# A change to a kernel

A Trainium2 kernel in Tile. Each change is traced through the code before it is run; then its result is given, and at the end why.

## The inputs

From the reference program:

~~~python
D_MODEL = 1024
BATCH = 1
SEQ = 512
DEPTH = 2
HEAD_DIM = 64
ROT_DIM = HEAD_DIM // 4
ROPE_THETA = 500000.0
EPS = 1e-6
Q_BLOCK = 128
A_HEADS = 4
IDX_HEADS = 8
IDX_DIM = 64
INDEX_TOPK = 256
B_HEADS = 4
MOBA_BLOCK = 256
MOBA_TOPK = 3
MOBA_Q_CHUNK = 16
C_HEADS = 4
C_VDIM = 2 * HEAD_DIM
D_FF = 2816
WIDTH_A = A_HEADS * HEAD_DIM
WIDTH_B = B_HEADS * HEAD_DIM
WIDTH_C = C_HEADS * C_VDIM
MIX_WIDTH = WIDTH_A + WIDTH_B + WIDTH_C
IN_SPLITS = (A_HEADS * HEAD_DIM, HEAD_DIM, HEAD_DIM, IDX_HEADS * IDX_DIM, IDX_DIM, IDX_HEADS,
             B_HEADS * HEAD_DIM, B_HEADS * HEAD_DIM, B_HEADS * HEAD_DIM,
             C_HEADS * 2 * HEAD_DIM, C_HEADS * 2 * HEAD_DIM, C_HEADS * C_VDIM,
             D_MODEL, D_MODEL, D_MODEL)
IN_WIDTH = sum(IN_SPLITS)
kernel_name = 'hybrid_dsa_moba_diffattn_macaron'
_drawn_inputs = setup_inputs
def setup_inputs(seed: int = 0) -> dict:
    key = jax.random.key(seed)
    ks = jax.random.split(key, 14)
    x = jax.random.normal(ks[0], (BATCH, SEQ, D_MODEL), jnp.float32)
    offset = jax.random.randint(ks[1], (BATCH, 1), 0, 4096, dtype=jnp.int32)
    positions = (offset + jnp.arange(SEQ, dtype=jnp.int32)[None, :]).astype(jnp.int32)
    norm_g = 1.0 + 0.02 * jax.random.normal(ks[2], (DEPTH, 3, D_MODEL), jnp.float32)
    w_in = jax.random.normal(ks[3], (DEPTH, D_MODEL, IN_WIDTH), jnp.float32) * D_MODEL ** -0.5
    qk_norm_g = 1.0 + 0.02 * jax.random.normal(ks[4], (DEPTH, 6, HEAD_DIM), jnp.float32)
    lambda_params = 0.1 * jax.random.normal(ks[5], (DEPTH, 4, HEAD_DIM), jnp.float32)
    diff_subln_g = 1.0 + 0.02 * jax.random.normal(ks[6], (DEPTH, C_VDIM), jnp.float32)
    w_branch = jnp.concatenate([
        jax.random.normal(ks[7], (DEPTH, WIDTH_A, D_MODEL), jnp.float32) * WIDTH_A ** -0.5,
        jax.random.normal(ks[8], (DEPTH, WIDTH_B, D_MODEL), jnp.float32) * WIDTH_B ** -0.5,
        jax.random.normal(ks[9], (DEPTH, WIDTH_C, D_MODEL), jnp.float32) * WIDTH_C ** -0.5], axis=1)
    w_out = jax.random.normal(ks[10], (DEPTH, D_MODEL, D_MODEL), jnp.float32) * D_MODEL ** -0.5
    ffn_w_gate = jax.random.normal(ks[11], (DEPTH, 2, D_MODEL, D_FF), jnp.float32) * D_MODEL ** -0.5
    ffn_w_up = jax.random.normal(ks[12], (DEPTH, 2, D_MODEL, D_FF), jnp.float32) * D_MODEL ** -0.5
    ffn_w_down = jax.random.normal(ks[13], (DEPTH, 2, D_FF, D_MODEL), jnp.float32) * D_FF ** -0.5
    return {'x': x, 'positions': positions, 'norm_g': norm_g, 'w_in': w_in, 'qk_norm_g': qk_norm_g,
            'lambda_params': lambda_params, 'diff_subln_g': diff_subln_g, 'w_branch': w_branch,
            'w_out': w_out, 'ffn_w_gate': ffn_w_gate, 'ffn_w_up': ffn_w_up, 'ffn_w_down': ffn_w_down}
def setup_inputs(seed=0):
    import zlib
    import numpy as np
    out = dict(_drawn_inputs(seed))
    spreads = {}
    factors = {'qk_norm_g': 3.599, 'diff_subln_g': 4.379}
    for name, (base, spread) in spreads.items():
        noise = np.random.default_rng([zlib.crc32(name.encode()), seed]).standard_normal(out[name].shape)
        drawn = base * np.exp(spread * noise) if base else spread * noise
        out[name] = __import__('jax').numpy.asarray(drawn.astype(out[name].dtype))
    for name, factor in factors.items():
        out[name] = (out[name] * factor).astype(out[name].dtype)
    return out
~~~

## The kernel

This version passes the check below. Parts that the changes do not touch are left out, as marked.

~~~python
import itertools
import math
from collections import deque
from contextlib import ExitStack, contextmanager, nullcontext
import numpy as np
import concourse.bass as bass
import concourse.tile as tile
from concourse import mybir
from concourse.masks import make_identity
from concourse._compat import with_exitstack
F32 = mybir.dt.float32
F32R = mybir.dt.float32r
BF16 = mybir.dt.bfloat16
I32 = mybir.dt.int32
AF = mybir.ActivationFunctionType
ALU = mybir.AluOpType
AX = mybir.AxisListType
P = 128
T = 512
NT = T // P
D = 1024
KD = D // P
DFF = 2816
NF = DFF // P
DEPTH = 2
HD = 64
EPS = 1e-6
TOPK = 128
NEG = -1e30
TAKEN = -3e38
WCOLS = 1024
SLOTS = 52
# ... lines 33 to 35 left out
PT = 3
ST = 2
RAW = 4
QL = 4
HL = 4
BANKS = {"mm": 2, "sc": 3, "tr": 3}
WARM = 9
RATE = 1
PICKS = 0.36
LAG_I, LAG_N = 4, 7
LAG_S, LAG_H = 4, 3
LAG_T, LAG_C, LAG_V = 3, 5, 2
AHEAD = 4
FF_PARTS = [4, 4, 4, 4, 6]
PLAIN = 4
H2 = T // 2
Q4 = KD // 2
INV_FREQ = [float.fromhex(h) for h in (
    "0x1.0000000000000p+0", "0x1.8d275e0000000p-3", "0x1.3411900000000p-5", "0x1.ddee9c0000000p-8",
    "0x1.72ba440000000p-10", "0x1.1f91f00000000p-12", "0x1.be21880000000p-15", "0x1.5a0f4e0000000p-17")]
_SPLITS = [256, 64, 64, 512, 64, 8, 256, 256, 256, 512, 512, 512, 1024, 1024, 1024]
_OFF = np.cumsum([0] + _SPLITS)
QA, KA, VA, QI, KI, WI, QB, KB, VB, QC, KC, VC, GA, GB, GC = [
    np.arange(_OFF[i], _OFF[i + 1]) for i in range(15)]
GROUPS = {
# ... lines 61 to 69 left out
def trunk_kernel(ctx, tc, xt_in, pos_in, ng_in, wgu, wdn, wgrp, wgate, wbr_s, wbr_c, wo, qkg_in, lam_in, subg_in, out):
    nc = tc.nc
    V, S, G, PE = nc.vector, nc.scalar, nc.gpsimd, nc.tensor
    const = ctx.enter_context(tc.tile_pool(name="const", bufs=1))
    big = ctx.enter_context(tc.tile_pool(name="big", bufs=1))
    wp = ctx.enter_context(tc.tile_pool(name="wp", bufs=1))
    tmp = ctx.enter_context(tc.tile_pool(name="tmp", bufs=2))
    phase = []
    sm = ctx.enter_context(tc.tile_pool(name="sm", bufs=3))
    ps = ctx.enter_context(tc.tile_pool(name="ps", bufs=1, space=bass.MemoryType.PSUM))
    dram = ctx.enter_context(tc.tile_pool(name="dram", bufs=1, space=bass.MemoryType.DRAM))
    _n = [0]
    def nm(s):
        _n[0] += 1
        return f"{s}_{_n[0]}"
    def bank(tag="mm"):
        return ps.tile([P, 512], F32, tag=tag, name=nm(tag), bufs=BANKS[tag])
    def slot(dt=F32, tag="h", cols=512):
        return big.tile([P, cols], dt, tag=tag, name=nm(tag), bufs=SLOTS)
    def temp(tag, dt=F32, cols=512, bufs=2):
        return (phase[-1] if tag in ("p0", "p1", "pt", "e", "u") else tmp).tile([P, cols], dt, tag=tag, name=nm(tag), bufs=bufs)
    zeros = tmp.tile([P, T], BF16, name="zeros", tag="t2", bufs=2)
    V.memset(zeros, 0.0)
    idle = bank("tr")
    for _ in range(WARM):
        PE.matmul(idle, zeros[:, :P], zeros, start=True, stop=True)
    ident = const.tile([P, P], F32, name="ident")
    make_identity(nc, ident)
    ident_r = const.tile([P, P], F32R, name="ident_r")
    V.tensor_copy(ident_r, ident)
    one = const.tile([P, 1], F32, name="one")
    V.memset(one, 1.0)
    ones = const.tile([P, P], F32R, name="ones")
    V.tensor_copy(ones, one.to_broadcast([P, P]))
    mean_col = const.tile([P, 1], F32, name="mean_col")
    V.memset(mean_col, 1.0 / D)
    neghalf = const.tile([P, 16], F32, name="neghalf")
    V.memset(neghalf, -0.5)
    causal = const.tile([P, 512], BF16, name="causal")
# ... lines 109 to 111 left out
    ng = const.tile([P, DEPTH * 3 * KD], F32, name="ng")
    nc.scalar.dma_start(ng, ng_in)
    qkg = const.tile([P, DEPTH * 6, HD], F32, name="qkg")
    subg = const.tile([P, DEPTH], F32, name="subg")
    x = [slot() for _ in range(KD)]
    warm = const.tile([P, 1], F32, name="warm")
    S.activation(warm, mean_col, AF.Silu)
    lam_init = [0.8 - 0.6 * math.exp(-0.3 * l) for l in range(DEPTH)]
    neg_lam = const.tile([P, DEPTH], F32, name="neg_lam")
    rc = const.tile([P, NT, 16], F32, name="rc")
    rs = const.tile([P, NT, 16], F32, name="rs")
    def tables_loads():
        lp = phase[-1].tile([P, DEPTH, 4, HD], F32, name="lp", tag="e", bufs=2)
        posi = const.tile([P, NT], I32, name="posi")
        nc.scalar.dma_start(qkg, bass.AP(tensor=qkg_in.tensor, offset=qkg_in.offset,
                                         ap=[[0, P], [1, DEPTH * 6 * HD]]))
        nc.scalar.dma_start(lp, bass.AP(tensor=lam_in.tensor, offset=lam_in.offset,
                                        ap=[[0, P], [1, DEPTH * 4 * HD]]))
        nc.scalar.dma_start(posi, pos_in)
        nc.scalar.dma_start(subg, subg_in)
        return lp, posi
    def tables(lp, posi):
        V.tensor_scalar(qkg[:, 0::2, :], qkg[:, 0::2, :], HD ** -0.5, None, op0=ALU.mult)
        lprod = tmp.tile([P, DEPTH, 2, HD], F32, name="lprod", tag="t1", bufs=T1)
        for l in range(DEPTH):
            V.tensor_tensor(lprod[:, l], lp[:, l, 0::2, :], lp[:, l, 1::2, :], op=ALU.mult)
        lsum = const.tile([P, DEPTH, 2], F32, name="lsum")
        V.reduce_sum(lsum, lprod, axis=AX.X)
        lexp = const.tile([P, DEPTH, 2], F32, name="lexp")
        S.activation(lexp, lsum, AF.Exp)
        for l in range(DEPTH):
            V.tensor_tensor(neg_lam[:, l:l + 1], lexp[:, l, 1:2], lexp[:, l, 0:1], op=ALU.subtract)
            V.tensor_scalar(neg_lam[:, l:l + 1], neg_lam[:, l:l + 1], -lam_init[l], None, op0=ALU.add)
        posf = const.tile([P, NT, 1], F32, name="posf")
        V.tensor_copy(posf.rearrange("p t o -> p (t o)"), posi)
        invf = const.tile([P, 1, 8], F32, name="invf")
        for i, f in enumerate(INV_FREQ):
            V.memset(invf[:, :, i:i + 1], f)
        ang = const.tile([P, NT, 8], F32, name="ang")
        kk = const.tile([P, NT, 8], F32, name="kk")
        V.tensor_tensor(ang, posf.to_broadcast([P, NT, 8]), invf.to_broadcast([P, NT, 8]), op=ALU.mult)
        magic = 12582912.0
        V.tensor_scalar(kk, ang, 1.0 / (2 * math.pi), magic, op0=ALU.mult, op1=ALU.add)
        V.tensor_scalar(kk, kk, -magic, None, op0=ALU.add)
        c1, c2 = 25 / 4, 17 / 512
        c3 = round((2 * math.pi - c1 - c2) * 2 ** 23) / 2 ** 23
        for c in (c1, c2, c3, 2 * math.pi - c1 - c2 - c3):
            V.scalar_tensor_tensor(ang, kk, -c, ang, op0=ALU.mult, op1=ALU.add)
        V.tensor_scalar(ang, ang, 3.1415925, -3.1415925, op0=ALU.min, op1=ALU.max)
        S.activation(rs[:, :, 8:], ang, AF.Sin)
        V.scalar_tensor_tensor(kk, ang, -1.0, ang, op0=ALU.mult, op1=ALU.max)
        V.tensor_scalar(kk, kk, -1.0, math.pi / 2, op0=ALU.mult, op1=ALU.add)
        S.activation(rc[:, :, :8], kk, AF.Sin)
        V.tensor_copy(rc[:, :, 8:], rc[:, :, :8])
        V.tensor_scalar(rs[:, :, :8], rs[:, :, 8:], -1.0, None, op0=ALU.mult)
    @contextmanager
    def behind(ins):
        traced = nc.cur_bb.bb.instructions
        start = len(traced)
        yield
        for i in nc.cur_bb.bb.instructions[start:]:
            tc.add_manual_dep(i, ins.name,
                              mybir.DependencyInfo(mybir.DependencyClass.NoSync, mybir.DependencyReason.DATA),
                              reason="behind")
    def load_w(src, cols, pieces=1):
        raw = wp.tile([P, WCOLS], F32, tag="raw", name=nm("raw"), bufs=RAW)
        hi = wp.tile([P, WCOLS], F32R, tag="hi", name=nm("hi"), bufs=HL)
        lo = wp.tile([P, WCOLS], F32R, tag="lo", name=nm("lo"), bufs=HL)
        for i in range(pieces):
            sl = slice(i * cols // pieces, (i + 1) * cols // pieces)
            nc.sync.dma_start(raw[:, sl], src[:, sl])
            S.activation(hi[:, sl], raw[:, sl], AF.Copy)
            V.tensor_tensor(lo[:, sl], raw[:, sl], hi[:, sl].bitcast(F32), op=ALU.subtract)
        return hi, lo
    def mm3(o, ah, al, bh, bl, first, last, onto=False):
        PE.matmul(o, ah, bl, start=first, stop=False, skip_group_check=onto)
        PE.matmul(o, ah, bh, start=False, stop=False, skip_group_check=onto)
        last_mm[0] = PE.matmul(o, al, bh, start=False, stop=last, skip_group_check=onto)
        return last_mm[0]
    last_mm = [None]
    class Norm:
        def __init__(self, idx):
            self.idx = idx
            self.h, self.l = {}, {}
            self.ops = {j: [] for j in range(1, 8)}
            self.acc = temp("acc", bufs=1)
            self.squared = 0
            self.stages = [self.mean_square, self.broadcast]
            self.tag = "tr" if idx % 3 == 1 else "mm"
        def gain(self, c):
            return ng[:, self.idx * KD + c:self.idx * KD + c + 1]
        def fold(self, i):
            L, R = slice(0, H2), slice(H2, T)
# ... lines 205 to 223 left out
            for j, pair, sl in ((1, b11, slice(0, H2)), (2, odd, L), (3, odd, R), (5, (ah, al), L), (7, (ah, al), R),
                                (6, (bh, bl), L), (4, (bh, bl), R)):
                self.ops[j].append(tuple(t[:, sl] for t in pair))
        def chunk(self, c, xc, squares=True):
            h, l = slot(F32R), slot(F32R)
            S.activation(h, xc, AF.Copy, scale=self.gain(c))
            V.scalar_tensor_tensor(l, xc, self.gain(c), h.bitcast(F32), op0=ALU.mult, op1=ALU.subtract)
            self.h[c], self.l[c] = h, l
            if squares:
                self.square(xc)
        def square(self, xc):
            if self.squared == 0:
                S.activation(self.acc, xc, AF.Square)
            else:
                sq = temp("t0")
                S.activation(sq, xc, AF.Square)
                V.tensor_tensor(self.acc, self.acc, sq, op=ALU.add)
            self.squared += 1
        def advance(self, mm):
            if self.stages:
                with behind(mm.ins):
                    stage = self.stages.pop(0)
                    stage()
                    if stage == self.mean_square:
                        self.diagonals()
        def mean_square(self):
            p = bank(self.tag)
            for t in range(NT):
                PE.matmul(p[:, t:t + 1], self.acc[:, t * P:(t + 1) * P], mean_col, start=True, stop=True)
            ms = sm.tile([P, NT], F32, name=nm("ms"), tag="ms")
            V.tensor_scalar(ms, p[:, :NT], EPS, None, op0=ALU.add)
            self.rn = sm.tile([P, NT, 1], F32, name=nm("rn"), tag="rn")
            G.tensor_tensor(self.rn.rearrange("p t o -> p (t o)"), ms, neghalf[:, :NT], op=ALU.pow)
        def diagonals(self):
            parts = sm.tile([P, 2, NT, 1], F32R, name=nm("rnp"), tag="rnp", bufs=1)
            V.tensor_copy(parts[:, 0], self.rn)
            V.tensor_tensor(parts[:, 1], self.rn, parts[:, 0].bitcast(F32), op=ALU.subtract)
            self.dg = [tmp.tile([P, T], F32R, tag=tag, name=nm("dg"), bufs=b) for tag, b in (("t1", T1), ("t2", 2))]
            for e, dg in enumerate(self.dg):
                V.tensor_tensor(dg.rearrange("p (t q) -> p t q", t=NT), ident_r[:, None, :].bitcast(F32).to_broadcast([P, NT, P]),
                                parts[:, e].bitcast(F32).to_broadcast([P, NT, P]), op=ALU.mult)
        def broadcast(self):
            pb = bank(self.tag)
            for e, dg in enumerate(self.dg):
                PE.matmul(pb, ones, dg, start=e == 0, stop=e == 1)
            self.rb = temp("rb", bufs=1)
            S.activation(self.rb, pb, AF.Copy)
    class Split:
        def __init__(self, tiles, src):
            self.tiles, self.src = tiles, src
            self.h = self.l = None
        def hi(self):
            self.h, self.l = self.tiles()
            S.activation(self.h, self.src, AF.Copy)
        def lo(self):
            V.tensor_tensor(self.l, self.src, self.h.bitcast(F32), op=ALU.subtract)
        def at(self, i):
            sl = slice(i * P, (i + 1) * P)
            return self.h[:, sl], self.l[:, sl]
    @contextmanager
    def in_order():
        traced = nc.cur_bb.bb.instructions
        start = len(traced)
        yield
        last = {}
        for i in traced[start:]:
            if i.engine in last:
                tc.add_manual_dep(i, last[i.engine].name,
                                  mybir.DependencyInfo(mybir.DependencyClass.NoSync, mybir.DependencyReason.DATA),
                                  reason="in order")
            last[i.engine] = i
    def raw_w():
        return wp.tile([P, WCOLS], F32, tag="raw", name=nm("raw"), bufs=RAW)
    def wide(cols=WCOLS):
        return lambda: tuple(wp.tile([P, WCOLS], F32R, tag=t, name=nm(t), bufs=HL)[:, :cols] for t in ("hi", "lo"))
    def quarter():
        return tuple(phase[-1].tile([P, 512], F32R, tag=t, name=nm(t), bufs=QL) for t in ("qhi", "qlo"))
    def hidden():
        return slot(F32R), slot(F32R)
    L, R = slice(0, H2), slice(H2, T)
    class Plain:
        def __init__(self, n, src, pieces=1):
            self.n = n
            raws = [raw_w(), raw_w()]
            self.g, self.u = (Split(wide(), r) for r in raws)
            for p in range(pieces):
                sl = slice((pieces - 1 - p) * WCOLS // pieces, (pieces - p) * WCOLS // pieces)
                for j, r in enumerate(raws):
                    nc.sync.dma_start(r[:, sl], src[:, j * WCOLS + sl.start:j * WCOLS + sl.stop])
            self.early, self.mid, self.defer, self.rest = [self.g], [], [self.u], []
        def sums(self):
            pass
        def mm(self, to, w, k, order):
            return mm3(to, *w.at(k // 2 + (0 if k % 2 else Q4)), self.n.h[k], self.n.l[k], k == order[0], k == order[-1])
        def banks(self):
            self.pg, self.pu = bank("tr"), bank("sc")
        def parts(self, to, w):
            def part(j):
                for k in (2 * j, 2 * j + 1):
                    self.mm(to, w, k, range(KD))
            return [lambda j=j: part(j) for j in range(4)]
        def first(self):
            self.banks()
            return self.parts(self.pg, self.g)
        def second(self):
            return self.parts(self.pu, self.u)
        def left(self): pass
        def right(self): pass
        def early_u(self): pass
        def late_u(self): pass
        def scaled(self):
            self.e = temp("t0")
            V.tensor_tensor(self.e, self.pg, self.n.rb, op=ALU.mult)
        def silu(self):
            self.s = temp("t1", bufs=T1)
            S.activation(self.s, self.e, AF.Silu)
        def half(self):
            V.tensor_tensor(self.s, self.s, self.n.rb, op=ALU.mult)
            self.hf = temp("t2")
        def done(self):
            V.tensor_tensor(self.hf, self.pu, self.s, op=ALU.mult)
            self.out = Split(hidden, self.hf)
    class Folded(Plain):
        def __init__(self, n, src):
            self.n = n
            ph = phase[-1]
            self.r0 = raw_w()
            self.sa = ph.tile([P, WCOLS], F32, tag="sa", name=nm("sa"), bufs=2)
            a22 = ph.tile([P, 512], F32, tag="a22", name=nm("a22"), bufs=2)
            nc.sync.dma_start(self.sa, src[:, 512:1536])
            nc.sync.dma_start(self.r0, src[:, :WCOLS])
            nc.sync.dma_start(a22, src[:, 1024:1536])
            for j in (1, 0):
                G.dma_start(self.sa[:, j * 512:(j + 1) * 512], src[:, 1536:], accum_op=ALU.add)
            self.a1, self.a22 = Split(wide(), self.r0), Split(quarter, a22)
            self.s31 = Split(wide(), self.sa)
        def sums(self):
            sb = phase[-1].tile([P, WCOLS], F32, tag="sb", name=nm("sb"), bufs=1)
            V.tensor_tensor(sb[:, :512], self.r0[:, 512:], self.sa[:, 512:], op=ALU.add)
            V.tensor_tensor(sb[:, 512:], self.r0[:, :512], sb[:, :512], op=ALU.add)
            self.s2, self.s4 = Split(quarter, sb[:, :512]), Split(quarter, sb[:, 512:])
            self.early, self.mid, self.defer, self.rest = [self.a1], [self.s2], [self.s31, self.s4], [self.a22]
        def product(self, j, to, first):
            w, at = {1: (self.a1, 4), 2: (self.a1, 0), 3: (self.s4, 0), 4: (self.a22, 0), 5: (self.s31, 4),
                     6: (self.s2, 0), 7: (self.s31, 0)}[j]
            for i in range(Q4):
                mm3(to, *w.at(at + i), *self.n.ops[j][i], first and i == 0, i == Q4 - 1, not first)
        def first(self):
            self.q, self.o = bank("sc"), bank("tr")
            ql, o = self.q[:, L], self.o
            return [lambda: self.product(1, ql, True), lambda: self.product(2, o[:, L], True), lambda: self.product(6, ql, False)]
        def second(self):
            ql, o = self.q[:, L], self.o
            return [lambda: self.product(5, o[:, R], True), lambda: self.product(7, ql, False),
                    lambda: self.product(3, o[:, R], False), lambda: self.product(4, ql, False)]
        def left(self):
            self.e = phase[-1].tile([P, T], F32, tag="e", name=nm("e"), bufs=2)
            S.activation(self.e[:, L], self.q[:, L], AF.Copy)
        def right(self):
            S.activation(self.e[:, R], self.q[:, L], AF.Copy)
        def early_u(self):
            self.up = phase[-1].tile([P, H2], F32, tag="u", name=nm("u"), bufs=2)
            S.activation(self.up, self.o[:, R], AF.Copy)
        def late_u(self):
            V.tensor_tensor(self.up, self.q[:, L], self.up, op=ALU.add)
        def scaled(self):
            V.tensor_tensor(self.e, self.e, self.o, op=ALU.add)
            V.tensor_tensor(self.e, self.e, self.n.rb, op=ALU.mult)
        def half(self):
            V.scalar_tensor_tensor(self.s, self.s, -1.0, self.n.rb, op0=ALU.mult, op1=ALU.mult)
            self.hf = temp("t2")
            V.tensor_tensor(self.hf[:, R], self.up, self.s[:, R], op=ALU.mult)
        def done(self):
            V.tensor_tensor(self.hf[:, L], self.q[:, L], self.s[:, L], op=ALU.mult)
            self.out = Split(hidden, self.hf)
    def x_from(src, c):
        nc.sync.dma_start(x[c], src[:, c, :])
        return x[c]
    def ffn(l, half, n, nxt, aside=None, x_src=None):
        with in_order():
            ffn_steps(l, half, n, nxt, aside, x_src)
    def ffn_steps(l, half, n, nxt, aside, x_src):
        ends = np.cumsum(FF_PARTS).tolist()
        starts = [0] + ends[:-1]
        cold = x_src is not None
        chunks = {}
        def load(i):
            if i < NF and i not in chunks:
                chunks[i] = (Plain(n, wgu[l, half, i], 2 if cold and i == 0 else 1) if i < PLAIN
                             else Folded(n, wgu[l, half, i]))
        def down_w(p, ds):
            cols = FF_PARTS[p] * P
            r = raw_w()
            for j, d in enumerate(ds):
                nc.sync.dma_start(r[:, j * cols:(j + 1) * cols], wdn[l, half, d, :, starts[p] * P:ends[p] * P])
            return Split(wide(cols * len(ds)), r[:, :cols * len(ds)])
        def down(o, w, at, p, ks):
            for k in ks:
                c = chunks[starts[p] + k].out
                mm3(o, *w.at(at * FF_PARTS[p] + k), c.h, c.l, k == 0, k == FF_PARTS[p] - 1)
        def residual(o, d):
            V.scalar_tensor_tensor(x[d], o, 0.5, x[d], op0=ALU.mult, op1=ALU.add)
        plan = {starts[p + 1] + 1 + t: (p, (2 * t, 2 * t + 1)) for p in range(len(FF_PARTS) - 1) for t in range(4)}
        downs = {}
        def load_down(i):
            if i in plan:
                downs[i] = down_w(*plan[i])
        pairs = deque(range(Q4))
        known = 1 if cold else 0
        if cold:
            n.chunk(0, x_from(x_src, 0), False)
            load(0)
            for c in (2, 4, 6, 1, 3, 5, 7):
                x_from(x_src, c)
            load(1)
            a = chunks[0]
            for half_, cs in ((slice(512, 1024), (2, 4, 6)), (slice(0, 512), (1, 3, 5, 7))):
                for w in (a.g, a.u):
                    if w.h is None:
                        w.h, w.l = w.tiles()
                    S.activation(w.h[:, half_], w.src[:, half_], AF.Copy)
                    V.tensor_tensor(w.l[:, half_], w.src[:, half_], w.h[:, half_].bitcast(F32), op=ALU.subtract)
                for c in cs:
                    n.chunk(c, x[c], False)
            a.banks()
            order = (0, 2, 4, 6, 1, 3, 5, 7)
            for k in order:
                a.mm(a.pg, a.g, k, order)
                a.mm(a.pu, a.u, k, order)
            chunks[1].g.hi()
            chunks[1].g.lo()
            load(2)
        else:
            load(0)
            load(1)
            chunks[0].g.hi()
            chunks[0].g.lo()
        pending = []
        for i in range(1 if cold else 0, NF + 1):
            a, b, c = chunks.get(i), chunks.get(i - 1), chunks.get(i + 1)
            load(i + 2)
            load_down(i + 1)
            fa = deque(a.first()) if a else deque()
            sb = deque(b.second()) if b and not (cold and i == 1) else deque()
            dn = plan.get(i)
            if i == NF:
                ws = [down_w(len(FF_PARTS) - 1, (d,)) for d in range(2)]
                ws[0].hi()
                ws[0].lo()
                o_tail = bank()
                fa = deque([lambda j=j: down(o_tail, ws[0], 0, len(FF_PARTS) - 1, (2 * j, 2 * j + 1)) for j in range(2)])
            def pe(units):
                if units:
                    units.popleft()()
            def act(chunk, stage):
                if chunk:
                    getattr(chunk, stage)()
            ready = [chunks[j] for j in range(i) if i > known and not hasattr(chunks[j], "s")] if i > known else []
            if a:
                for w in a.defer[:1]:
                    w.hi()
            for o, d in pending:
                residual(o, d)
            pending = []
            if cold and i == 1:
                for k in range(KD):
                    n.square(x[k])
            pe(fa)
            act(a, "left")
            if a:
                for w in a.defer[:1]:
                    w.lo()
                for w in a.defer[1:]:
                    w.hi()
            if i == known + 1:
                n.diagonals()
            pe(sb)
            act(b, "early_u")
            if a:
                for w in a.defer[1:]:
                    w.lo()
            if c:
                c.sums()
            pe(fa)
            if c:
                for w in c.early:
                    w.hi()
                for w in c.early:
                    w.lo()
            pe(sb)
            act(b, "late_u")
            pe(fa)
            act(a, "right")
            for _ in range(2 * (i > 1) if cold else 1):
                if pairs:
                    n.fold(pairs.popleft())
            if a:
                for w in a.rest:
                    w.hi()
            if i == known + 1:
                n.stages.pop(0)()
            pe(sb)
            for r in ready:
                r.scaled()
                if r is not b:
                    r.silu()
                    r.half()
                    r.done()
                    r.out.hi()
                    r.out.lo()
            if i + 1 in downs:
                downs[i + 1].hi()
            if a:
                for w in a.rest:
                    w.lo()
            if b in ready:
                b.silu()
            if i + 1 in downs:
                downs[i + 1].lo()
            os_ = []
            if dn:
                p, ds = dn
                o = bank()
                down(o, downs[i], 0, p, range(FF_PARTS[p]))
                residual(o, ds[0])
            if c:
                for w in c.mid:
                    w.hi()
            if b in ready:
                b.half()
            while fa or sb:
                pe(sb)
                pe(fa)
            if i == known:
                n.stages.pop(0)()
            if b in ready:
                b.done()
                b.out.hi()
            if dn:
                o = bank()
                down(o, downs[i], 1, p, range(FF_PARTS[p]))
                pending.append((o, ds[1]))
            if c:
                for w in c.mid:
                    w.lo()
            if b in ready:
                b.out.lo()
            if cold and i == 2:
                held = tables_loads()
            if cold and i == 3:
                tables(*held)
        p = len(FF_PARTS) - 1
        for d in range(KD):
            if d + 2 < KD:
                ws.append(down_w(p, (d + 2,)))
            if d:
                ws[d].hi()
                ws[d].lo()
            o = bank() if d else o_tail
            down(o, ws[d], 0, p, range(0 if d else 4, FF_PARTS[p]))
            residual(o, d)
            if nxt is None:
                nc.sync.dma_start(out[:, d, :], x[d])
            else:
                nxt.chunk(d, x[d])
            if aside is not None:
                nc.sync.dma_start(aside[:, d, :], x[d])
    def mixer(l, n, nxt, aside):
        goff = {}
        o_ = 0
        for name, cols in GROUPS.items():
            goff[name] = o_
            o_ += KD * len(cols)
        def per_tile(cols):
            n_ = 512 // cols
            tiles = [slot() for _ in range(NT // n_)]
            return lambda t: tiles[t // n_][:, (t % n_) * cols:(t % n_ + 1) * cols]
        def project(name):
            w_cols = len(GROUPS[name])
            kk_ = 2
            ws = []
            for k in range(0, KD, kk_):
                ws.append(load_w(wgrp[l, :, goff[name] + k * w_cols:goff[name] + (k + kk_) * w_cols], kk_ * w_cols))
            for t in range(NT):
                o = bank()
                for k in range(KD):
                    wh, wl = ws[k // kk_]
                    sl = slice((k % kk_) * w_cols, (k % kk_ + 1) * w_cols)
                    xh, xl = n.h[k][:, t * P:(t + 1) * P], n.l[k][:, t * P:(t + 1) * P]
                    PE.matmul(o[:, :w_cols], xl, wh[:, sl], start=k == 0, stop=False)
                    PE.matmul(o[:, :w_cols], xh, wh[:, sl], start=False, stop=False)
                    last_dense[0] = PE.matmul(o[:, :w_cols], xh, wl[:, sl], start=False, stop=k == KD - 1)
                    if k % 2 and k < KD - 1:
                        yield t, None
                yield t, o
        def rope(v, t, nh):
            a = sm.tile([P, 8, 16], F32, name=nm("ra"), tag="ra", bufs=2)
            b = sm.tile([P, 8, 16], F32, name=nm("rb_"), tag="rb_", bufs=2)
            ct = rc[:, t:t + 1, :].to_broadcast([P, nh, 16])
            G.tensor_tensor(a[:, :nh], v[:, :, :16], ct, op=ALU.mult)
            s0 = rs[:, t:t + 1, :8].to_broadcast([P, nh, 8])
            s1 = rs[:, t:t + 1, 8:].to_broadcast([P, nh, 8])
            G.tensor_tensor(b[:, :nh, :8], v[:, :, 8:16], s0, op=ALU.mult)
            G.tensor_tensor(b[:, :nh, 8:], v[:, :, :8], s1, op=ALU.mult)
            G.tensor_tensor(v[:, :, :16], a[:, :nh], b[:, :nh], op=ALU.add)
        def normed(o, t, spec):
# ... lines 630 to 634 left out
            ss = sm.tile([P, 8, 1], F32, name=nm("ss"), tag="ss")
# ... lines 636 to 638 left out
            def scaled():
                V.tensor_tensor(v[:, :nh], v[:, :nh], ss[:, :nh].to_broadcast([P, nh, HD]), op=ALU.mult)
                h0 = 0
                for row, hn in spec:
                    G.tensor_tensor(v[:, h0:h0 + hn], v[:, h0:h0 + hn],
                                    qkg[:, row:row + 1, :].to_broadcast([P, hn, HD]), op=ALU.mult)
                    h0 += hn
                rope(v[:, :nh], t, nh)
# ... lines 647 to 650 left out
        def defer(steps, fn):
            late.append([steps, fn])
        def tick():
            for e in late:
                e[0] -= 1
            due = [e for e in late if e[0] <= 0]
            late[:] = [e for e in late if e[0] > 0]
            with behind(last_dense[0].ins):
                for _, fn in due:
                    fn()
        def to_heads(v, nh, t, dst, lag, done):
            s = phase[-1].tile([P, 8, 2, HD], F32R, tag="st", name=nm("st"), bufs=ST)
            def split():
                S.activation(s[:, :nh, 0, :], v[:, :nh], AF.Copy)
                V.tensor_tensor(s[:, :nh, 1, :], v[:, :nh], s[:, :nh, 0, :].bitcast(F32), op=ALU.subtract)
                defer(LAG_H, turn)
            def turn():
                ps_ = [bank("tr") for _ in range(0, nh, 4)]
                for h in range(nh):
                    PE.transpose(ps_[h // 4][:, h % 4 * P:(h % 4 + 1) * P].bitcast(F32R),
                                 s[:, h].rearrange("p a d -> p (a d)"), ident_r)
                for h in sorted(range(nh), key=lambda h: (h % 4, h)):
                    nc.any.tensor_copy(dst[h][:, t * P:(t + 1) * P], ps_[h // 4][:, h % 4 * P:(h % 4 + 1) * P])
                done[0] += 1
            defer(lag, split)
        def swapped(src):
            d = slot(F32R)
            nc.sync.dma_start(d[:HD, :].bitcast(F32), src[HD:, :].bitcast(F32))
            nc.sync.dma_start(d[HD:, :].bitcast(F32), src[:HD, :].bitcast(F32))
            return d
        def scores(q, k1, k2, i):
            o = bank("sc")[:, :(i + 1) * P]
            ql = q[:, i * P:(i + 1) * P]
            PE.matmul(o, ql, k2[:, :(i + 1) * P], start=True, stop=False)
            PE.matmul(o, ql, k1[:, :(i + 1) * P], start=False, stop=True)
            return o
        def softmax_parts(q, k1, k2, i, mask, tag):
            o = scores(q, k1, k2, i)
            w = (i + 1) * P
            mx = sm.tile([P, 1], F32, name=nm("mx"), tag="mx", bufs=4)
            pr = temp(tag, bufs={"p0": P0, "p1": P1}[tag])
            V.tensor_tensor_reduce(out=pr[:, :w], in0=o, in1=mask, scale=-1.0, scalar=-TAKEN,
                                   op0=ALU.add, op1=ALU.min, accum_out=mx)
            den = sm.tile([P, 1], F32, name=nm("den"), tag="den", bufs=4)
            S.activation(pr[:, :w], pr[:, :w], AF.Exp, scale=-1.0, bias=mx, accum_out=den)
            return pr, den
        def turned(pr, i, then, lag):
            w = (i + 1) * P
            def turn():
                p = bank("tr")
                for j in range(i + 1):
                    PE.transpose(p[:, j * P:(j + 1) * P], pr[:, j * P:(j + 1) * P], ident)
                pt = temp("pt", bufs=PT)
                nc.any.tensor_copy(pt[:, :w], p[:, :w])
                then(pt)
            defer(lag, turn)
        def weighted(pr, i, v, then, lag):
            def values(pt):
                o = bank("tr")[:, :P]
                for j in range(i + 1):
                    PE.matmul(o, pt[:, j * P:(j + 1) * P], v(j), start=j == 0, stop=j == i)
                then(o)
            turned(pr, i, lambda pt: defer(LAG_V, lambda: values(pt)), lag)
        def weighted_pair(prs, i, vs, then, lag):
            pts = []
            def values():
                o = bank("tr")[:, :P]
                for j in range(i + 1):
                    for e in range(2):
                        PE.matmul(o[e * HD:(e + 1) * HD], vs[e](j), pts[e][:, j * P:(j + 1) * P], start=j == 0, stop=j == i)
                then(o)
            def collect(pt):
                pts.append(pt)
                if len(pts) == 2:
                    defer(LAG_V, values)
            for pr in prs:
# ... lines 727 to 731 left out
        wi = sm.tile([P, NT, 8], F32, name=nm("wi"), tag="wi", bufs=1)
        va = phase[-1].tile([P, NT, HD], F32, tag="va", name=nm("va"), bufs=1)
        def dense_qi():
            for t, o in project("qi"):
                if o is None:
                    yield True
                    continue
                n.advance(last_dense[0])
                v = temp("t1", bufs=T1).rearrange("p (h d) -> p h d", d=HD)
                S.activation(v, o.rearrange("p (h d) -> p h d", d=HD), AF.Copy, scale=n.rn[:, t, :])
                rope(v, t, 8)
                to_heads(v, 8, t, qis, LAG_I, ready["i"])
                yield True
        def dense_ki():
            for t, o in project("ki"):
                if o is None:
                    yield True
                    continue
                v = temp("t1", bufs=T1).rearrange("p (h d) -> p h d", d=HD)
                S.activation(v[:, 0], o[:, :HD], AF.Copy, scale=n.rn[:, t, :])
                rope(v[:, :1], t, 1)
                to_heads(v, 1, t, kis, LAG_I, ready["i"])
                S.activation(vb(t), o[:, 64:320], AF.Copy, scale=n.rn[:, t, :])
                V.tensor_scalar(wi[:, t, :], o[:, 320:328], n.rn[:, t, :], 512 ** -0.5, op0=ALU.mult, op1=ALU.mult)
                yield True
        ready = {k: [0] for k in ("i", "b", "c0", "c1", "a")}
        def dense_qk(name, rows, qs, ks):
            for t, o in project(name):
                if o is None:
                    yield True
                    continue
                v = normed(o, t, [(base + rows[0], 4), (base + rows[1], 4)])
                to_heads(v, 8, t, qs + ks, LAG_N, ready[name])
                yield True
        def dense_vc():
            for t, o in project("vc"):
                if o is None:
                    yield True
                    continue
                S.activation(vc(t), o, AF.Copy, scale=n.rn[:, t, :])
                yield True
        def dense_a():
            for t, o in project("a"):
                if o is None:
                    yield True
                    continue
                v = normed(o, t, [(base + 0, 4), (base + 1, 1)])
                to_heads(v, 5, t, qa + ka, LAG_N, ready["a"])
                S.activation(va[:, t, :], o[:, 320:384], AF.Copy, scale=n.rn[:, t, :])
                yield True
        units = {"a": 0, "b": 0, "c": 0}
        def causal_mask(i):
            return causal[:, 512 - (i + 1) * P:]
        iscore = []
        masks = [causal_mask(0)]
        def index_scores():
            ki2 = swapped(kis[0])
            for i in range(1, NT):
                w = (i + 1) * P
                acc = slot()
                for h in range(8):
# ... lines 793 to 795 left out
                    V.scalar_tensor_tensor(acc[:, :w], r[:, :w], wi[:, i, h:h + 1],
                                           causal[:, 512 - w:] if h == 0 else acc[:, :w], op0=ALU.mult, op1=ALU.add)
                    yield 1
                iscore.append(acc)
        def choose():
            for i in range(1, NT):
                w = (i + 1) * P
                acc = iscore[i - 1]
                for _ in range(TOPK // 8):
                    m8 = sm.tile([P, 8], F32, name=nm("m8"), tag="m8", bufs=4)
                    V.max(out=m8, in_=acc[:, :w])
                    V.match_replace(out=acc[:, :w], in_to_replace=m8, in_values=acc[:, :w], imm_value=TAKEN)
                    yield True
                mk = phase[-1].tile([P, w], BF16, tag=f"mask{i}", name=nm("mask"), bufs=1)
                V.tensor_scalar(mk, acc[:, :w], -2e38, NEG, op0=ALU.is_gt, op1=ALU.mult)
                masks.append(mk)
        def attend(name, qs, ks, k2s, mask, v, on):
            for pair in range(2):
                heads = 2 * pair, 2 * pair + 1
                if k2s is None:
                    k2 = {h: swapped(ks[h]) for h in heads}
                else:
                    if not k2s:
                        k2s.append(swapped(ks[0]))
                    k2 = {h: k2s[0] for h in heads}
                hi, lo = on[pair]
                for i in range(NT):
                    prs = []
                    for h in heads:
                        pr, den = softmax_parts(qs[h], ks[h], k2[h], i, mask(i), "p0")
                        rd = sm.tile([P, 1], F32, name=nm("rd"), tag="rd", bufs=4)
                        V.reciprocal(rd, den)
                        V.tensor_scalar(pr[:, :(i + 1) * P], pr[:, :(i + 1) * P], rd, None, op0=ALU.mult)
                        prs.append(pr)
                        if h % 2 == 0:
                            yield 2
                    def split(o, hi=hi[:, i * P:(i + 1) * P], lo=lo[:, i * P:(i + 1) * P]):
                        S.activation(hi, o, AF.Copy)
                        V.tensor_tensor(lo, o, hi.bitcast(F32), op=ALU.subtract)
                        units[name] += 2
                    weighted_pair(prs, i, [lambda j, h=h: v(j, h) for h in heads], split, LAG_T)
                    yield 2
        def attend_c(qs, ks, half, on):
            for hh in range(2):
                h = 2 * half + hh
                k2 = [swapped(ks[2 * hh]), swapped(ks[2 * hh + 1])]
                for i in range(NT):
# ... lines 843 to 846 left out
                    f = sm.tile([P, 1], F32, name=nm("f"), tag="f")
                    V.reciprocal(f, d1)
                    V.scalar_tensor_tensor(f, f, neg_lam[:, l:l + 1], d0, op0=ALU.mult, op1=ALU.mult)
                    r0 = sm.tile([P, 1], F32, name=nm("r0"), tag="r0", bufs=8)
# ... lines 851 to 855 left out
        def sub_norm(o, to, r0):
            V.tensor_scalar(to, o, r0, None, op0=ALU.mult)
            sq = temp("t0")
            ss = sm.tile([P, 1], F32, name=nm("css"), tag="css")
            S.activation(sq[:, :P], to, AF.Square, accum_out=ss)
            V.tensor_scalar(ss, ss, 1.0 / P, EPS, op0=ALU.mult, op1=ALU.add)
            G.tensor_tensor(ss, ss, neghalf[:, :1], op=ALU.pow)
            V.tensor_scalar(to, to, ss, 1.0 - lam_init[l], op0=ALU.mult, op1=ALU.mult)
            units["c"] += 1
        def chain(*gens):
            for g in gens:
                yield from g
# ... lines 868 to 874 left out
        def channels(on, scale):
            res = []
            for tl in on:
                p = bank("tr")
                for t in range(NT):
                    PE.transpose(p[:, t * P:(t + 1) * P], tl[:, t * P:(t + 1) * P], ident)
                h, lo = slot(F32R), slot(F32R)
                S.activation(h, p, AF.Copy, scale=scale)
                V.scalar_tensor_tensor(lo, p, scale, h.bitcast(F32), op0=ALU.mult, op1=ALU.subtract)
                res.append((h, lo))
            return res
        m = []
        def gate(b, d, dst):
            w = load_w(wgate[l, d, b], WCOLS)
            o = bank()
            for k in range(KD):
                last_dense[0] = mm3(o, w[0][:, k * P:(k + 1) * P], w[1][:, k * P:(k + 1) * P], n.h[k], n.l[k],
                                    k == 0, k == KD - 1)
                if k % 2 and k < KD - 1:
                    yield True
            V.tensor_tensor(dst, o, n.rb, op=ALU.mult)
            S.activation(dst, dst, AF.Tanh, scale=0.5)
# ... lines 897 to 911 left out
        def gated(b):
            for d in range(KD):
                g = temp("t2")
                yield from gate(b, d, g)
                yield True
                product(b, d, g)
                yield True
        ga = [slot() for _ in range(KD)]
        def gates_ahead(ds):
            for d in ds:
                yield from gate(0, d, ga[d])
                yield True
        wy = {}
        outs = {}
        def finished(b):
            if b not in outs:
                outs[b] = (lambda: on_a, lambda: on_b, lambda: channels(on_c, subg[:, l:l + 1]))[b]()
            return outs[b]
# ... lines 930 to 971 left out
        known = AHEAD
# ... lines 973 to 994 left out
    def stage(name):
        with tc.tile_pool(name=name, bufs=1) as pool:
            phase.append(pool)
            yield
            phase.pop()
    for l in range(DEPTH):
        n1, n2 = Norm(3 * l + 1), Norm(3 * l + 2)
        n3 = Norm(3 * l + 3) if l + 1 < DEPTH else None
        aside = dram.tile([P, KD, T], F32, name=nm("aside"))
# ... lines 1004 to 1036 left out
_ORDER = ["xt", "pos", "ng", "wgu", "wdn", "wgrp", "wgate", "wbr_s", "wbr_c", "wo", "qkg", "lam", "subg"]
def kernel(**inputs):
# ... lines 1039 to 1043 left out
    for name in _ORDER:
        v = np.ascontiguousarray(arrays[name])
        feed[f"in_{name}"] = v
        args.append(nc.dram_tensor(f"in_{name}", v.shape, mybir.dt.from_np(v.dtype), kind="ExternalInput").ap())
    out = nc.dram_tensor("out_xt", (P, KD, T), F32, kind="ExternalOutput").ap()
# ... lines 1049 to 1054 left out
~~~

## The check

Each version is built for the chip and then run in the instruction-level simulator with its race detector on. The run must end, and the outputs must be finite and agree with the reference within bounds. A version can fail by a data race, a semaphore race, a deadlock, NaN or inf, wrong values, a read of memory that it has not written, or a refusal by the build. The simulator fills memory that was never written with NaN and refuses most reads of bytes that still belong to an earlier tile. Tile gives a tile its slot at its first write; tiles of one tag take their slots in the order in which the code first writes them, while other ready work may be reordered; a deadlock over slots is found when the kernel is built.

## Change 1, to the kernel above

~~~diff
--- before.py
+++ after.py
@@ -142,6 +142,7 @@
         for l in range(DEPTH):
             V.tensor_tensor(neg_lam[:, l:l + 1], lexp[:, l, 1:2], lexp[:, l, 0:1], op=ALU.subtract)
             V.tensor_scalar(neg_lam[:, l:l + 1], neg_lam[:, l:l + 1], -lam_init[l], None, op0=ALU.add)
+        yield
         posf = const.tile([P, NT, 1], F32, name="posf")
         V.tensor_copy(posf.rearrange("p t o -> p (t o)"), posi)
         invf = const.tile([P, 1, 8], F32, name="invf")
@@ -153,15 +154,18 @@
         magic = 12582912.0
         V.tensor_scalar(kk, ang, 1.0 / (2 * math.pi), magic, op0=ALU.mult, op1=ALU.add)
         V.tensor_scalar(kk, kk, -magic, None, op0=ALU.add)
+        yield
         c1, c2 = 25 / 4, 17 / 512
         c3 = round((2 * math.pi - c1 - c2) * 2 ** 23) / 2 ** 23
         for c in (c1, c2, c3, 2 * math.pi - c1 - c2 - c3):
             V.scalar_tensor_tensor(ang, kk, -c, ang, op0=ALU.mult, op1=ALU.add)
         V.tensor_scalar(ang, ang, 3.1415925, -3.1415925, op0=ALU.min, op1=ALU.max)
+        yield
         S.activation(rs[:, :, 8:], ang, AF.Sin)
         V.scalar_tensor_tensor(kk, ang, -1.0, ang, op0=ALU.mult, op1=ALU.max)
         V.tensor_scalar(kk, kk, -1.0, math.pi / 2, op0=ALU.mult, op1=ALU.add)
         S.activation(rc[:, :, :8], kk, AF.Sin)
+        yield
         V.tensor_copy(rc[:, :, 8:], rc[:, :, :8])
         V.tensor_scalar(rs[:, :, :8], rs[:, :, 8:], -1.0, None, op0=ALU.mult)
     @contextmanager
@@ -313,6 +317,8 @@
             self.early, self.mid, self.defer, self.rest = [self.g], [], [self.u], []
         def sums(self):
             pass
+        def load_rest(self):
+            pass
         def mm(self, to, w, k, order):
             return mm3(to, *w.at(k // 2 + (0 if k % 2 else Q4)), self.n.h[k], self.n.l[k], k == order[0], k == order[-1])
         def banks(self):
@@ -349,14 +355,16 @@
             ph = phase[-1]
             self.r0 = raw_w()
             self.sa = ph.tile([P, WCOLS], F32, tag="sa", name=nm("sa"), bufs=2)
-            a22 = ph.tile([P, 512], F32, tag="a22", name=nm("a22"), bufs=2)
+            self.src = src
             nc.sync.dma_start(self.sa, src[:, 512:1536])
             nc.sync.dma_start(self.r0, src[:, :WCOLS])
-            nc.sync.dma_start(a22, src[:, 1024:1536])
             for j in (1, 0):
                 G.dma_start(self.sa[:, j * 512:(j + 1) * 512], src[:, 1536:], accum_op=ALU.add)
-            self.a1, self.a22 = Split(wide(), self.r0), Split(quarter, a22)
-            self.s31 = Split(wide(), self.sa)
+            self.a1, self.s31 = Split(wide(), self.r0), Split(wide(), self.sa)
+        def load_rest(self):
+            a22 = phase[-1].tile([P, 512], F32, tag="a22", name=nm("a22"), bufs=2)
+            nc.sync.dma_start(a22, self.src[:, 1024:1536])
+            self.a22 = Split(quarter, a22)
         def sums(self):
             sb = phase[-1].tile([P, WCOLS], F32, tag="sb", name=nm("sb"), bufs=1)
             V.tensor_tensor(sb[:, :512], self.r0[:, 512:], self.sa[:, 512:], op=ALU.add)
@@ -409,7 +417,7 @@
         chunks = {}
         def load(i):
             if i < NF and i not in chunks:
-                chunks[i] = (Plain(n, wgu[l, half, i], 2 if cold and i == 0 else 1) if i < PLAIN
+                chunks[i] = (Plain(n, wgu[l, half, i], 2 if cold and i == 0 else 1) if i < PLAIN + cold
                              else Folded(n, wgu[l, half, i]))
         def down_w(p, ds):
             cols = FF_PARTS[p] * P
@@ -461,17 +469,21 @@
         pending = []
         for i in range(1 if cold else 0, NF + 1):
             a, b, c = chunks.get(i), chunks.get(i - 1), chunks.get(i + 1)
+            load_down(i + 2)
             load(i + 2)
-            load_down(i + 1)
+            if c:
+                c.load_rest()
             fa = deque(a.first()) if a else deque()
             sb = deque(b.second()) if b and not (cold and i == 1) else deque()
             dn = plan.get(i)
+            last = len(FF_PARTS) - 1
             if i == NF:
-                ws = [down_w(len(FF_PARTS) - 1, (d,)) for d in range(2)]
-                ws[0].hi()
-                ws[0].lo()
-                o_tail = bank()
-                fa = deque([lambda j=j: down(o_tail, ws[0], 0, len(FF_PARTS) - 1, (2 * j, 2 * j + 1)) for j in range(2)])
+                ws = [down_w(last, (d,)) for d in range(3)]
+                os_ = [bank(), bank()]
+                for w in ws[:2]:
+                    w.hi()
+                    w.lo()
+                fa = deque([lambda j=j: down(os_[0], ws[0], 0, last, (2 * j, 2 * j + 1)) for j in range(2)])
             def pe(units):
                 if units:
                     units.popleft()()
@@ -540,26 +552,23 @@
                 b.silu()
             if i + 1 in downs:
                 downs[i + 1].lo()
-            os_ = []
+            while fa or sb:
+                pe(sb)
+                pe(fa)
+            if i == known:
+                n.stages.pop(0)()
+            if c:
+                for w in c.mid:
+                    w.hi()
+            if b in ready:
+                b.half()
+                b.done()
+                b.out.hi()
             if dn:
                 p, ds = dn
                 o = bank()
                 down(o, downs[i], 0, p, range(FF_PARTS[p]))
                 residual(o, ds[0])
-            if c:
-                for w in c.mid:
-                    w.hi()
-            if b in ready:
-                b.half()
-            while fa or sb:
-                pe(sb)
-                pe(fa)
-            if i == known:
-                n.stages.pop(0)()
-            if b in ready:
-                b.done()
-                b.out.hi()
-            if dn:
                 o = bank()
                 down(o, downs[i], 1, p, range(FF_PARTS[p]))
                 pending.append((o, ds[1]))
@@ -568,19 +577,20 @@
                     w.lo()
             if b in ready:
                 b.out.lo()
-            if cold and i == 2:
-                held = tables_loads()
-            if cold and i == 3:
-                tables(*held)
-        p = len(FF_PARTS) - 1
+            if cold and i == PLAIN:
+                pieces = tables(*tables_loads())
+            if cold and i > PLAIN + 2:
+                next(pieces, None)
+        down(os_[0], ws[0], 0, last, (4,))
+        down(os_[1], ws[1], 0, last, range(5))
         for d in range(KD):
+            if d + 3 < KD:
+                ws.append(down_w(last, (d + 3,)))
             if d + 2 < KD:
-                ws.append(down_w(p, (d + 2,)))
-            if d:
-                ws[d].hi()
-                ws[d].lo()
-            o = bank() if d else o_tail
-            down(o, ws[d], 0, p, range(0 if d else 4, FF_PARTS[p]))
+                ws[d + 2].hi()
+                ws[d + 2].lo()
+            o = os_[d] if d < 2 else bank()
+            down(o, ws[d], 0, last, range(5 if d < 2 else 0, FF_PARTS[last]))
             residual(o, d)
             if nxt is None:
                 nc.sync.dma_start(out[:, d, :], x[d])
~~~

### Trace

1. The hunks, in order.
   - `tables`: four `yield`s make it a generator of five pieces. It reads `lp`, `posi`, `qkg` and writes `qkg`, `neg_lam`, `rc`, `rs`.
   - `Plain.load_rest`: empty.
   - `Folded`: the `a22` tile and its DMA move from the constructor to `load_rest`. `self.src` is kept.
   - `load`: `PLAIN + cold`, so five Plain chunks when cold.
   - Loop head: `load_down(i + 2)` goes ahead of `load(i + 2)`, and `c.load_rest()` is added. At `i == NF`, three down weights (tag `raw`) and two `mm` banks.
   - Loop tail: the `while` drain and `n.stages` move ahead of `mid.hi`, `half`, `done` and both down products.
   - Tables: loads at `i == PLAIN`, pieces from `i > PLAIN + 2`.
   - Final loop: `ws` is prefetched three ahead, and the first two banks are pre-filled with k = 0..4.

2. Does chunk 4, now Plain when cold, read a weight arrangement meant for Folded? `_layout` is left out, so only the printed consumers speak.
   - Plain takes g from columns 0:1024 and u from 1024:2048, with odd k at blocks 0..3 and even k at 4..7.
   - Folded uses columns 512:1024 for product 1 (`b11`) and 0:512 for product 2 (`odd`), the same halves.
   - The sums are all additions: `A11 + A21`, `A21 + A22`, `A11 + (A21 + A22)`, `A12 + ...`. Solving the output combination for C12 gives T6 = B12 - B11 - B22 and T5 = B11 - B12. So C22 = M1 + M6 + M7 + M5 comes out as minus the u product.
   - `V.scalar_tensor_tensor(self.s, self.s, -1.0, ...)` in Folded's `half` restores the sign.
   - Hence unnegated u serves both classes, and no sign fault follows from the printed lines.

3. Is `self.a22` set before its first reader? `sums` builds `self.rest = [self.a22]`. When cold, chunk 5 is loaded at i=3 and is `c` at i=4. There `c.load_rest()` runs before `c.sums()`. When not cold, chunk 4 is `c` at i=3. At i=21, `chunks.get(22)` is None and `if c:` skips it. Closed.

4. Raw slots (RAW = 4), cold.
   - i=2 loads c4g and c4u. i=3 loads d5, then r0 of chunk 5.
   - d5 takes c3g's slot, whose readers ran in `early` at i=2. r0 takes c3u's slot, freed by `defer` at i=3.
   - i=4 loads d6 and r0_6 into the slots of c4g (`early` at i=3) and c4u (`defer` at i=4).
   - i=5 loads d7 into r0_5's slot, read at i=4 by `sums` and `early`, and r0_7 into d5's, split at i=4.
   - The queue of writers does not stall on a later instruction of its own chain.

5. Tag `e` of the phase pool. Who shares it?
   - `tables_loads` has `lp = phase[-1].tile([P, DEPTH, 4, HD], F32, name="lp", tag="e", bufs=2)`, 2 x 4 x 64 x 4 = 2048 bytes per partition.
   - `Folded.left` has `self.e = phase[-1].tile([P, T], F32, tag="e", ..., bufs=2)`, also 2048 bytes.
   - Plain's `scaled` uses `temp("t0")` from another pool. So `lp` and the Folded `e` tiles compete for two slots.
   - Before the change, `lp` was written at i=2 and last read at i=3, ahead of the first Folded `left` at i=4.

6. First writes by tag after the change, run by hand.
   - End of i=4: `pieces = tables(*tables_loads())`. The arguments are evaluated at once, so the DMA writes `lp`: slot 0. The generator body does not start.
   - i=5: `a` is chunk 5, Folded. `act(a, "left")` writes e5: slot 1.
   - i=6: `a` is chunk 6. `act(a, "left")` must write e6 and needs slot 0 or slot 1.
   - End of i=5 and of i=6: `if cold and i > PLAIN + 2: next(pieces, None)` tests 5 > 6 and 6 > 6, both false.
   - End of i=7: the first `next` runs `V.tensor_tensor(lprod[:, l], lp[:, l, 0::2, :], ...)`, the only readers of `lp`.

7. Can slot 1 be free for e6 instead? e5 is read at i=6, where `b` is chunk 5: `r.scaled()` adds into it, then `b.silu()` reads it with `S.activation(self.s, self.e, AF.Silu)`. Both come later in i=6 than `act(a, "left")`. The silu is on ScalarE, and so is the copy of `left`. `ffn` wraps everything in `in_order()`, which adds a dependency from each instruction to the previous one on its engine. The silu of chunk 5 therefore cannot go ahead of `left` of chunk 6. Slot 1 is not free.

8. Can slot 0 be freed by running the `lp` reads early?
   - They are VectorE instructions, and `in_order()` chains them behind all VectorE work of i=6 and i=7.
   - Among that work, after `left` at i=6, is `for w in a.defer[1:]: w.lo()`. This is the VectorE subtraction for `s4` of chunk 6, and it reads the `h` written by `w.hi()` on ScalarE.
   - That `hi` is traced after `act(a, "left")`, hence chained behind it.
   - So `left` of chunk 6 waits for `lp`'s release. The release waits for VectorE at i=7. VectorE waits for `s4`'s `lo` at i=6, which waits for ScalarE behind `left`. The cycle is closed.

9. Could the tag order let e6 precede `lp`? Tiles of one tag are first written in code order, and the `lp` DMA is traced at i=4. Its issue is on the ScalarE queue, also in the in-order chain. Later tiles of the tag cannot overtake it, so slot 0 is held whenever e6 is asked for.

10. Remaining places.
    - Tail banks: `os_` takes both `mm` banks at i=22. `plan` keys run 5..20, so `dn` is None at 21 and 22, and the pending residual of 20 is issued at 21. In the last loop d=2 asks for a bank after `residual(o, 0)` has read the first.
    - Accumulation in `os_[0]`: k = 0..3 in the two `fa` units, then 4, then 5 with the stop. `os_[1]`: 0..4, then 5. Each group has its own bank, so the clearing of written-bits over a whole bank, which the Trainium skill describes under PSUM, does not cross groups.
    - Table pieces: five `next` calls at i=7..11 would finish `rc` and `rs` before the mixer reads them.
    - `qlo`/`qhi`: `mid.hi` still comes after `rest.hi`, so the order of first writes is unchanged.

11. Weighing. Steps 2, 3, 4 and 10 yield no fault. Steps 5 to 8 give a cycle over two slots of tag `e` that no schedule avoids, because both engines' orders are fixed by `in_order()`. It arises from delaying the `lp` reads to i=7 while Folded chunks begin at i=5. A deadlock over slots is found when the kernel is built, so this should be met before any value is computed.

Verdict before the run: it deadlocks (chance of passing: 4 in 100).

### Result

The version deadlocked.

~~~text
DeadlockException: Deadlock detected!
Tile e_187_838 (needed by I-839, InstActivation from kernel.py::389) is waiting for a slot of tag 'e' of pool 'ff00' (bufs=2); all of that tag's slots are held by e_160_696, lp_662.
Tile raw_206_979 (needed by I-980, InstDMACopy from kernel.py::426) is waiting for a slot of tag 'raw' of pool 'wp' (bufs=4); all of that tag's slots are held by raw_152_668, raw_153_671, raw_179_809, raw_180_812.
If the tiles on a line above must be live at the same time, raise bufs= for their tag or give some of them another tag.
  line 1059, in kernel: with tile.TileContext(nc) as tc:
~~~

## Trying a fix

Steps 5 to 8 found it: e_187_838 is chunk 6's e, e_160_696 chunk 5's, lp_662 the table load. raw_206_979 only waits behind them. The fault is `i > PLAIN + 2`: the first piece must run at i=5, freeing lp before chunk 6 asks, with no extra slot.

~~~diff
--- before.py
+++ after.py
@@ -580,5 +580,5 @@
             if cold and i == PLAIN:
                 pieces = tables(*tables_loads())
-            if cold and i > PLAIN + 2:
+            if cold and i > PLAIN:
                 next(pieces, None)
         down(os_[0], ws[0], 0, last, (4,))
~~~

The first piece now reads lp at the end of i=5, so chunk 6's e can take slot 0 while chunk 5's holds slot 1. The VectorE work before those reads waits for nothing in i=6. The five pieces run at i=5 to 9, before the mixer, and no space is added. lprod takes a t1 tile after done has read chunk 4's s. What remains is a fault the deadlock hid, such as the left-out layout of chunk 4. Chance of passing: 88 in 100.

The patched version passed the check.

The run confirms that the build completes and the values agree; the patched version was not run on a chip. The patch cures the fault: chunk 6's `e` can take the slot that `lp` frees. It gives up two iterations of the delay, with the pieces at i=5 to 9. "the first piece must run at i=5" is too strong: with `bufs=2` a `next(pieces)` at the end of i=4, after the loads, also precedes that request.

## Why change 1 failed

The rule is the stated one: tiles of one tag are first written in code order, and a later one waits until a slot is released. `in_order()` in the code fixes each engine's order, so the releasing reads cannot move ahead. Before the change `tables(*held)` read `lp` at i=3, ahead of the first Folded `left` at i=4, so the table load never shared the tag with two live Folded tiles.

On a chip. The build stops while the instructions are being ordered, so no program exists and nothing reaches a chip.

The trace in hindsight. The forecast was right, and steps 5 to 8 decided it.

One false step, harmless: step 1 has the drain and `n.stages` "move ahead of `mid.hi`, `half`, `done` and both down products". `done` and the second down product already followed them; only `mid.hi`, `half` and the first down product change sides.

Step 4 stops at i=5, so the `raw` wait, a down weight load at i=7, lies beyond it and does not contradict it. Step 2 leans on `fold` and `_layout`, which are partly or wholly left out. The patched version keeps the fifth Plain chunk, the tail banks and the moved `a22`, and its pass settles those doubts together for the simulator, though no run tested one of these hunks alone.

To carry over. When a change delays the reads of a tile, list every tile of its tag that is first written between its load and its last read. At each of those first writes, check that this tile and the earlier ones that still have uses to come leave one of the `bufs` slots free, or one that a last use can free without waiting for that write, bearing in mind any enforced per-engine order.
